# MoE down projection: the low half of the transposed hidden tile is formed on TensorE, with the matmul passes regrouped and a constant table moved to a shorter-lived pool

A Trainium2 kernel in Tile, reviewed for correctness before it was run.

## The reference

~~~python
import jax, jax.numpy as jnp
from jax import lax
import numpy as np
D_MODEL = 1024
BATCH = 1
SEQ = 256
DEPTH = 2
MLA_HEADS = 6
MLA_NOPE = 64
MLA_ROPE = 32
MLA_V = 64
MLA_Q_RANK = 256
MLA_KV_RANK = 128
ATTN_Q_BLOCK = 128
RET_HEADS = 5
RET_DK = 64
RET_DV = 64
RET_CHUNK = 128
MOBA_HEADS = 5
MOBA_DH = 64
MOBA_BLOCK = 256
MOBA_TOPK = 3
MOBA_Q_CHUNK = 64
ROPE_THETA = 10000.0
LN_EPS = 1e-5
RMS_EPS = 1e-6
D_FF = 2816
N_EXPERTS = 8
TOP_K = 2
D_FF_EXPERT = 3584
DN_ALPHA = (2 * DEPTH) ** 0.25
DN_BETA = (8 * DEPTH) ** -0.25
W_MLA_OUT = MLA_HEADS * MLA_V
W_RET_OUT = RET_HEADS * RET_DV
W_MOBA_OUT = MOBA_HEADS * MOBA_DH
MIX_WIDTH = W_MLA_OUT + W_RET_OUT + W_MOBA_OUT
IN_SIZES = (MLA_Q_RANK, MLA_KV_RANK, MLA_ROPE,
            RET_HEADS * RET_DK, RET_HEADS * RET_DK, RET_HEADS * RET_DV, RET_HEADS * RET_DV,
            MOBA_HEADS * MOBA_DH, MOBA_HEADS * MOBA_DH, MOBA_HEADS * MOBA_DH)
D_IN = sum(IN_SIZES)
N_DENSE = (DEPTH + 1) // 2
N_MOE = DEPTH // 2
kernel_name = "hymba_mla_retnet_moba_deepnorm_moe"
def layer_norm(x, g, b):
    xf = x.astype(jnp.float32)
    mu = jnp.mean(xf, -1, keepdims=True)
    var = jnp.mean(jnp.square(xf - mu), -1, keepdims=True)
    return ((xf - mu) * lax.rsqrt(var + LN_EPS) * g.astype(jnp.float32) + b.astype(jnp.float32)).astype(x.dtype)
def rms_norm(x, g):
    xf = x.astype(jnp.float32)
    y = xf * lax.rsqrt(jnp.mean(jnp.square(xf), -1, keepdims=True) + RMS_EPS)
    return (y * g.astype(jnp.float32)).astype(x.dtype)
def rope_tables(n_pos, dim):
    pos = jnp.arange(n_pos, dtype=jnp.float32)
    inv = ROPE_THETA ** (-jnp.arange(0, dim, 2, dtype=jnp.float32) / dim)
    ang = pos[:, None] * inv[None, :]
    return jnp.cos(ang), jnp.sin(ang)
def apply_rope(x, cos, sin):
    shp = (1, cos.shape[0]) + (1,) * (x.ndim - 3) + (cos.shape[1],)
    c = cos.reshape(shp).astype(x.dtype)
    s = sin.reshape(shp).astype(x.dtype)
    x1, x2 = jnp.split(x, 2, axis=-1)
    return jnp.concatenate([x1 * c - x2 * s, x1 * s + x2 * c], axis=-1)
def mla_attention(c_q, c_kv, k_rope, q_norm_g, kv_norm_g, w_uq, w_ukv, cos, sin):
    B, S, _ = c_q.shape
    H, QB = MLA_HEADS, ATTN_Q_BLOCK
    q = (rms_norm(c_q, q_norm_g) @ w_uq).reshape(B, S, H, MLA_NOPE + MLA_ROPE)
    q_nope = q[..., :MLA_NOPE]
    q_pe = apply_rope(q[..., MLA_NOPE:], cos, sin)
    kv = (rms_norm(c_kv, kv_norm_g) @ w_ukv).reshape(B, S, H, MLA_NOPE + MLA_V)
    k_nope, v = kv[..., :MLA_NOPE], kv[..., MLA_NOPE:]
    k_pe = apply_rope(k_rope, cos, sin)
    scale = (MLA_NOPE + MLA_ROPE) ** -0.5
    nq = S // QB
    qn_blocks = q_nope.reshape(B, nq, QB, H, MLA_NOPE).transpose(1, 0, 2, 3, 4)
    qp_blocks = q_pe.reshape(B, nq, QB, H, MLA_ROPE).transpose(1, 0, 2, 3, 4)
    k_pos = jnp.arange(S)
    def block(args):
        qn, qp, start = args
        s = (jnp.einsum('bqhd,bkhd->bhqk', qn, k_nope)
             + jnp.einsum('bqhd,bkd->bhqk', qp, k_pe)).astype(jnp.float32) * scale
        q_pos = start + jnp.arange(QB)
        s = jnp.where(k_pos[None, :] <= q_pos[:, None], s, -jnp.inf)
        p = jax.nn.softmax(s, axis=-1).astype(v.dtype)
        return jnp.einsum('bhqk,bkhd->bqhd', p, v)
    o = lax.map(block, (qn_blocks, qp_blocks, jnp.arange(nq) * QB))
    return o.transpose(1, 0, 2, 3, 4).reshape(B, S, W_MLA_OUT)
def retention(q, k, v, g, cos, sin):
    B, S, _ = q.shape
    H, C = RET_HEADS, RET_CHUNK
    nc = S // C
    f32 = jnp.float32
    q = apply_rope(q.reshape(B, S, H, RET_DK), cos, sin)
    k = apply_rope(k.reshape(B, S, H, RET_DK), cos, sin) * (RET_DK ** -0.5)
    v = v.reshape(B, S, H, RET_DV)
    log_gamma = jnp.log(1.0 - 2.0 ** (-5.0 - jnp.arange(H, dtype=f32)))
    qc = q.reshape(B, nc, C, H, RET_DK)
    kc = k.reshape(B, nc, C, H, RET_DK)
    vc = v.reshape(B, nc, C, H, RET_DV)
    idx = jnp.arange(C, dtype=f32)
    diff = idx[:, None] - idx[None, :]
    decay_in = jnp.where(diff >= 0, jnp.exp(log_gamma[:, None, None] * jnp.maximum(diff, 0.0)), 0.0)
    intra = jnp.einsum('bnihd,bnjhd->bnhij', qc, kc).astype(f32) * decay_in
    o_intra = jnp.einsum('bnhij,bnjhe->bnihe', intra.astype(v.dtype), vc).astype(f32)
    k_decay = jnp.exp(log_gamma[:, None] * (C - 1.0 - idx))
    kv = jnp.einsum('bnjhd,hj,bnjhe->nbhde', kc.astype(f32), k_decay, vc.astype(f32))
    chunk_decay = jnp.exp(log_gamma * C)[None, :, None, None]
    def step(R, kv_n):
        return R * chunk_decay + kv_n, R
    _, R_prev = lax.scan(step, jnp.zeros((B, H, RET_DK, RET_DV), f32), kv)
    q_decay = jnp.exp(log_gamma[:, None] * (idx + 1.0))
    o_cross = jnp.einsum('bnihd,nbhde,hi->bnihe', qc.astype(f32), R_prev, q_decay)
    o = (o_intra + o_cross).reshape(B, S, H, RET_DV)
    mu = jnp.mean(o, -1, keepdims=True)
    var = jnp.mean(jnp.square(o - mu), -1, keepdims=True)
    o = ((o - mu) * lax.rsqrt(var + RMS_EPS)).reshape(B, S, W_RET_OUT)
    return (jax.nn.silu(g.astype(f32)) * o).astype(q.dtype)
def moba_attention(q, k, v):
    B, S, _ = q.shape
    H, dh, BLK, QC = MOBA_HEADS, MOBA_DH, MOBA_BLOCK, MOBA_Q_CHUNK
    f32 = jnp.float32
    nb = -(-S // BLK)
    Sp = nb * BLK
    pad = Sp - S
    def heads(t):
        t = jnp.pad(t.reshape(B, S, H, dh), ((0, 0), (0, pad), (0, 0), (0, 0)))
        return t.transpose(0, 2, 1, 3)
    q, k, v = heads(q), heads(k), heads(v)
    k_blk = k.reshape(B, H, nb, BLK, dh)
    v_blk = v.reshape(B, H, nb, BLK, dh)
    k_mean = jnp.mean(k_blk.astype(f32), axis=3)
    slopes = 2.0 ** (-8.0 * (jnp.arange(H, dtype=f32) + 1.0) / H)
    n_sel = min(MOBA_TOPK, nb - 1)
    scale = dh ** -0.5
    nqc = Sp // QC
    q_chunks = q.reshape(B, H, nqc, QC, dh).transpose(2, 0, 1, 3, 4)
    bi = jnp.arange(B)[:, None, None, None]
    hi = jnp.arange(H)[None, :, None, None]
    blk_off = jnp.arange(BLK)
    def chunk(args):
        qc, start = args
        blk = start // BLK
        q_pos = start + jnp.arange(QC)
        k_own = lax.dynamic_index_in_dim(k_blk, blk, axis=2, keepdims=False)
        v_own = lax.dynamic_index_in_dim(v_blk, blk, axis=2, keepdims=False)
        own_pos = blk * BLK + blk_off
        s_own = (jnp.einsum('bhqd,bhkd->bhqk', qc, k_own).astype(f32) * scale
                 - slopes[:, None, None] * (q_pos[:, None] - own_pos[None, :]).astype(f32))
        s_own = jnp.where(own_pos[None, :] <= q_pos[:, None], s_own, -jnp.inf)
        if n_sel == 0:
            p = jax.nn.softmax(s_own, axis=-1).astype(v.dtype)
            return jnp.einsum('bhqk,bhkd->bhqd', p, v_own)
        gate = jnp.einsum('bhqd,bhnd->bhqn', qc.astype(f32), k_mean)
        gate = jnp.where(jnp.arange(nb) < blk, gate, -jnp.inf)
        _, sel = lax.top_k(gate, n_sel)
        k_sel = k_blk[bi, hi, sel]
        v_sel = v_blk[bi, hi, sel]
        sel_pos = sel[..., None] * BLK + blk_off
        s_sel = (jnp.einsum('bhqd,bhqnkd->bhqnk', qc, k_sel).astype(f32) * scale
                 - slopes[:, None, None, None] * (q_pos[:, None, None] - sel_pos).astype(f32))
        slot_ok = jnp.arange(n_sel) < blk
        s_sel = jnp.where(slot_ok[:, None], s_sel, -jnp.inf)
        s_all = jnp.concatenate([s_sel.reshape(B, H, QC, n_sel * BLK), s_own], axis=-1)
        p = jax.nn.softmax(s_all, axis=-1).astype(v.dtype)
        p_sel = p[..., :n_sel * BLK].reshape(B, H, QC, n_sel, BLK)
        return (jnp.einsum('bhqnk,bhqnkd->bhqd', p_sel, v_sel)
                + jnp.einsum('bhqk,bhkd->bhqd', p[..., n_sel * BLK:], v_own))
    o = lax.map(chunk, (q_chunks, jnp.arange(nqc) * QC))
    o = o.transpose(1, 0, 3, 2, 4).reshape(B, Sp, W_MOBA_OUT)
    return o[:, :S]
def hybrid_mixer(x, w_in, q_norm_g, kv_norm_g, w_uq, w_ukv, beta_mla, beta_moba, w_o,
                 cos_a, sin_a, cos_b, sin_b):
    h = x @ w_in
    splits = [int(s) for s in np.cumsum(IN_SIZES)[:-1]]
    c_q, c_kv, k_rope, rq, rk, rv, rg, mq, mk, mv = jnp.split(h, splits, axis=-1)
    o_a = rms_norm(mla_attention(c_q, c_kv, k_rope, q_norm_g, kv_norm_g, w_uq, w_ukv, cos_a, sin_a), beta_mla)
    o_b = retention(rq, rk, rv, rg, cos_b, sin_b)
    o_c = rms_norm(moba_attention(mq, mk, mv), beta_moba)
    return jnp.concatenate([o_a, o_b, o_c], axis=-1) @ w_o
def swiglu(x, w_gate, w_up, w_down):
    return (jax.nn.silu(x @ w_gate) * (x @ w_up)) @ w_down
def moe_swiglu(x, w_router, w_gate, w_up, w_down):
    B, S, D = x.shape
    xt = x.reshape(B * S, D)
    logits = (xt @ w_router).astype(jnp.float32)
    top_v, top_i = lax.top_k(logits, TOP_K)
    top_w = jax.nn.softmax(top_v, axis=-1)
    gates = jnp.sum(jax.nn.one_hot(top_i, N_EXPERTS, dtype=jnp.float32) * top_w[..., None], axis=1)
    y = jnp.zeros((B * S, D), jnp.float32)
    for e in range(N_EXPERTS):
        y = y + gates[:, e:e + 1] * swiglu(xt, w_gate[e], w_up[e], w_down[e]).astype(jnp.float32)
    return y.astype(x.dtype).reshape(B, S, D)
def setup_inputs(seed: int = 0) -> dict:
    key = jax.random.key(seed)
    ks = jax.random.split(key, 24)
    f32 = jnp.float32
    nrm = lambda k, shp, s: jax.random.normal(k, shp, f32) * s
    x = jax.random.normal(ks[0], (BATCH, SEQ, D_MODEL), f32)
    col_scale = jnp.concatenate([
        jnp.full((s,), DN_BETA if i in (5, 9) else 1.0, f32) for i, s in enumerate(IN_SIZES)])
    w_in = nrm(ks[1], (DEPTH, D_MODEL, D_IN), D_MODEL ** -0.5) * col_scale
    ukv_scale = jnp.tile(jnp.concatenate([jnp.ones((MLA_NOPE,), f32), jnp.full((MLA_V,), DN_BETA, f32)]), MLA_HEADS)
    return {
        "x": x,
        "ln_emb_g": 1.0 + nrm(ks[2], (D_MODEL,), 0.02),
        "ln_emb_b": nrm(ks[3], (D_MODEL,), 0.02),
        "w_in": w_in,
        "q_norm_g": 1.0 + nrm(ks[4], (DEPTH, MLA_Q_RANK), 0.02),
        "kv_norm_g": 1.0 + nrm(ks[5], (DEPTH, MLA_KV_RANK), 0.02),
        "w_uq": nrm(ks[6], (DEPTH, MLA_Q_RANK, MLA_HEADS * (MLA_NOPE + MLA_ROPE)), MLA_Q_RANK ** -0.5),
        "w_ukv": nrm(ks[7], (DEPTH, MLA_KV_RANK, MLA_HEADS * (MLA_NOPE + MLA_V)), MLA_KV_RANK ** -0.5) * ukv_scale,
        "beta_mla": 1.0 + nrm(ks[8], (DEPTH, W_MLA_OUT), 0.02),
        "beta_moba": 1.0 + nrm(ks[9], (DEPTH, W_MOBA_OUT), 0.02),
        "w_o": nrm(ks[10], (DEPTH, MIX_WIDTH, D_MODEL), MIX_WIDTH ** -0.5 * DN_BETA),
        "ln1_g": 1.0 + nrm(ks[11], (DEPTH, D_MODEL), 0.02),
        "ln1_b": nrm(ks[12], (DEPTH, D_MODEL), 0.02),
        "ffn_w_gate": nrm(ks[13], (N_DENSE, D_MODEL, D_FF), D_MODEL ** -0.5 * DN_BETA),
        "ffn_w_up": nrm(ks[14], (N_DENSE, D_MODEL, D_FF), D_MODEL ** -0.5 * DN_BETA),
        "ffn_w_down": nrm(ks[15], (N_DENSE, D_FF, D_MODEL), D_FF ** -0.5 * DN_BETA),
        "router": nrm(ks[16], (N_MOE, D_MODEL, N_EXPERTS), D_MODEL ** -0.5),
        "exp_w_gate": nrm(ks[17], (N_MOE, N_EXPERTS, D_MODEL, D_FF_EXPERT), D_MODEL ** -0.5 * DN_BETA),
        "exp_w_up": nrm(ks[18], (N_MOE, N_EXPERTS, D_MODEL, D_FF_EXPERT), D_MODEL ** -0.5 * DN_BETA),
        "exp_w_down": nrm(ks[19], (N_MOE, N_EXPERTS, D_FF_EXPERT, D_MODEL), D_FF_EXPERT ** -0.5 * DN_BETA),
        "ln2_g": 1.0 + nrm(ks[20], (DEPTH, D_MODEL), 0.02),
        "ln2_b": nrm(ks[21], (DEPTH, D_MODEL), 0.02),
    }
def reference(x, ln_emb_g, ln_emb_b, w_in, q_norm_g, kv_norm_g, w_uq, w_ukv, beta_mla, beta_moba,
              w_o, ln1_g, ln1_b, ffn_w_gate, ffn_w_up, ffn_w_down, router, exp_w_gate, exp_w_up,
              exp_w_down, ln2_g, ln2_b):
    S = x.shape[1]
    cos_a, sin_a = rope_tables(S, MLA_ROPE)
    cos_b, sin_b = rope_tables(S, RET_DK)
    x = layer_norm(x, ln_emb_g, ln_emb_b)
    for l in range(DEPTH):
        mix = hybrid_mixer(x, w_in[l], q_norm_g[l], kv_norm_g[l], w_uq[l], w_ukv[l],
                           beta_mla[l], beta_moba[l], w_o[l], cos_a, sin_a, cos_b, sin_b)
        x = layer_norm(DN_ALPHA * x + mix, ln1_g[l], ln1_b[l])
        if l % 2 == 0:
            j = l // 2
            f = swiglu(x, ffn_w_gate[j], ffn_w_up[j], ffn_w_down[j])
        else:
            j = l // 2
            f = moe_swiglu(x, router[j], exp_w_gate[j], exp_w_up[j], exp_w_down[j])
        x = layer_norm(DN_ALPHA * x + f, ln2_g[l], ln2_b[l])
    return x
_drawn_inputs = setup_inputs
def setup_inputs(seed=0):
    import zlib
    import numpy as np
    out = dict(_drawn_inputs(seed))
    spreads = {}
    factors = {'q_norm_g': 8.0, 'kv_norm_g': 6.28, 'beta_mla': 8.0, 'beta_moba': 8.0}
    for name, (base, spread) in spreads.items():
        noise = np.random.default_rng([zlib.crc32(name.encode()), seed]).standard_normal(out[name].shape)
        drawn = base * np.exp(spread * noise) if base else spread * noise
        out[name] = __import__('jax').numpy.asarray(drawn.astype(out[name].dtype))
    for name, factor in factors.items():
        out[name] = (out[name] * factor).astype(out[name].dtype)
    return out
~~~

## The kernel before

This version passed the check below.

Parts that the change does not touch are left out, as marked.

~~~python
import math
from contextlib import ExitStack
import numpy as np
import concourse.bass as bass
import concourse.tile as tile
from concourse import mybir
from concourse._compat import with_exitstack
F32 = mybir.dt.float32
F32R = mybir.dt.float32r
BF16 = mybir.dt.bfloat16
AF = mybir.ActivationFunctionType
ALU = mybir.AluOpType
AX = mybir.AxisListType
PS = bass.MemoryType.PSUM
P = 128
D = 1024
S = 256
KD = D // P
DEPTH = 2
HA, HB, HC = 6, 5, 5
NOPE, ROPE, DV = 64, 32, 64
D_FF = 2816
NE = 8
FE = 3584
ALPHA = (2 * DEPTH) ** 0.25
LN_EPS = 1e-5
RMS_EPS = 1e-6
NEG = -1.0e30
SPL = 5
WR = (0, 0, 0, 0, 4)
EARLY = 13
WT = (3, 4)
START = (False, True, False, True)
R1, R2 = (0, 3), (0, 5)
WF = 6
HBUF = 3
NEXT = (False, False, True, False)
R3 = (0, 7)
WS = (8,3)
WL = (2, 2)
FENT = ((0, None, 2), (1, None, SPL))
ORDER = (0, 0, 0, 0, 1, 1, 1, 1, 1, 1, 0, 0, 2)
LAST = (7, 6)
HT_N, CHORE_N = 4, 4
W_A = 416
W_R = 320
GU_CH = D_FF // 256
FM = FE // 512
IN_A = 0
IN_QK = IN_A + 8 * W_A
IN_QK4 = IN_QK + 8 * 512
IN_MV = IN_QK4 + 8 * 128
IN_RQ = IN_MV + 8 * W_R
IN_RK = IN_RQ + 8 * W_R
IN_RV = IN_RK + 8 * W_R
IN_RG = IN_RV + 8 * W_R
IN_ALL = IN_RG + 8 * W_R
C_MA = 0
C_AL = C_MA + 256
C_DE = C_AL + HC * 256
C_CS = C_DE + HB * 256
C_CB = C_CS + 256
C_SB = C_CB + 2 * 64
C_ALL = C_SB + 2 * 64
M_ID = 0
M_IO = M_ID + 128
M_E8 = M_IO + 128
M_ALL = M_E8 + 8
V_Q = 0
V_KV = V_Q + 2 * 2
V_BE = V_KV + 2
V_CA = V_BE + 2 * 8
V_SA = V_CA + 2 * 32
V_ALL = V_SA + 2 * 32
@with_exitstack
def trunk(ctx: ExitStack, tc: tile.TileContext, x, consts, mconsts, vecs, lnrows, w_in, w_uq, w_ukv, w_o,
          ffn_gu, ffn_dn, router, e_gate, e_up, e_down, out):
    nc = tc.nc
    cpool = ctx.enter_context(tc.tile_pool(name="cpool", bufs=1))
    raws = ctx.enter_context(tc.tile_pool(name="raws", bufs=ORDER.count(0)))
    small = ctx.enter_context(tc.tile_pool(name="small", bufs=3))
    acc = ctx.enter_context(tc.tile_pool(name="acc", bufs=4, space=PS))
    wps = ctx.enter_context(tc.tile_pool(name="wps", bufs=4, space=PS))
    def bank(pool, name):
        return pool.tile([P, 512], F32, tag="acc" if pool is acc else "wps", name=name)
    mc = cpool.tile([P, M_ALL], F32, name="mc")
    vec = cpool.tile([P, V_ALL], F32, name="vec")
    mhalf = cpool.tile([P, 8], F32, name="mhalf")
    nc.vector.memset(mhalf, -0.5)
    ident = mc[:, M_ID:M_ID + 128]
    rw = cpool.tile([P, KD, NE], F32, name="rw")
    def load(t, src, eng=None):
        (eng or nc.sync).dma_start(t, src)
        return t
    def chunk(src, n, cut=2048, pools=(raws, raws), parts=1):
        segs = []
        def fetch(pool, tag, a, b, w, **kw):
            t = pool.tile([P, w], F32, tag=tag, name="raw", **kw)
# ... lines 99 to 113 left out
    plan = []
    last = [None, None]
    def after(*ins):
        st = ExitStack()
        for i in ins:
# ... lines 119 to 121 left out
    def split(src, n, lo_eng=None, to=None):
        hi, lo = to or [spl[0].tile([P, 1024], F32R, tag=t, name=t) for t in ("whi", "wlo")]
        ins, eng, late = plan.pop(0) if plan else ((), lo_eng, ())
        with after(*ins):
            last[0] = nc.scalar.copy(hi[:, :n], src)
        with after(*ins, *late):
            last[1] = (eng or nc.vector).tensor_tensor(lo[:, :n], src, hi.bitcast(F32)[:, :n], ALU.subtract)
        return hi, lo
    def hold_splits(*steps):
        plan.clear()
        for ins, eng, n, *late in steps:
            plan.extend([(ins, eng, late)] * n)
    def mm3(o, ahi, alo, bhi, blo, start, stop):
        nc.tensor.matmul(o, ahi, bhi, start=start, stop=False)
        nc.tensor.matmul(o, ahi, blo, start=False, stop=False)
        return nc.tensor.matmul(o, alo, bhi, start=False, stop=stop)
    def transpose(o, src):
        nc.tensor.transpose(o, src, ident)
    def rpow(o, src, n):
        nc.gpsimd.tensor_tensor(o, src, mhalf[:, :n], ALU.pow)
    def ln_half(r, n, s):
        if n == 0:
            nc.gpsimd.tensor_scalar(s[:, 2:3], s[:, 0:1], -1.0 / 512, None, ALU.mult)
        jk = wps.tile([P, 512], F32, tag="wps", name="jk")
        nc.scalar.activation(jk, r[:, n * 512:(n + 1) * 512], AF.Square, bias=s[:, 2:3], accum_out=s[:, 3 + n:4 + n])
    def ln_sum(r, src, ps, s, scale=ALPHA, halves=(0, 1)):
        for n in halves:
            cs = slice(n * 512, (n + 1) * 512)
            nc.vector.scalar_tensor_tensor(r[:, cs], src[:, cs], scale, ps[n], ALU.mult, ALU.add, accum_out=s[:, n:n + 1])
            ln_half(r, n, s)
# ... lines 152 to 158 left out
    def ln_norm(r, s, gb, t, o, pool=False):
# ... lines 160 to 170 left out
        return pw, nm
    def keep_warm(b, rhs, n, lhs=ident):
        for i in range(n):
            nc.tensor.matmul(b[:, 0:256], lhs, rhs[:, 0:256], start=True, stop=True)
# ... lines 175 to 181 left out
    def split_T(pts, tt, xhi, xlo, *wait):
        t_ = slice(tt * P, (tt + 1) * P)
        with after(*wait):
            for q in range(2):
                ks = slice(4 * q, 4 * q + 4)
# ... lines 187 to 190 left out
    def mixer(l, pool, poolb, cst, xhi, xlo, xres, raw, rest):
        qs = [slice(tt * P, (tt + 1) * P) for tt in range(2)]
        def kx(k, tt):
            return xhi[:, k, qs[tt]], xlo[:, k, qs[tt]]
        def proj_tok(off, n, post, kq=2, tt_outer=False, raw=None, rest=None):
            raw = chunk(w_in[l, :, off:off + 8 * n], 8 * n, 4 * n if kq < 3 else 6 * n) if raw is None else raw
            bs = [bank(acc, "pj") for _ in range(2)]
# ... lines 198 to 215 left out
            for tt in range(2):
                post(tt, bs[tt])
        def proj_feat(off, nt, kq, post):
            n = nt * P
            raw = chunk(w_in[l, :, off:off + 8 * n], 8 * n)
# ... lines 221 to 232 left out
        cn = pool.tile([P, 2, 416], F32, tag="cn", name="cn")
        kp = pool.tile([P, 2, 128], F32, tag="kp", name="kp")
        nc.gpsimd.memset(kp, 0.0)
        def post_A(tt, ps):
            ss = small.tile([P, 2], F32, tag="ss", name="ss")
            jk = pool.tile([P, D], BF16, tag="oa", name="jk")
            nc.scalar.activation(jk[:, 0:256], ps[:, 0:256], AF.Square, accum_out=ss[:, 0:1])
            nc.scalar.activation(jk[:, 256:384], ps[:, 256:384], AF.Square, accum_out=ss[:, 1:2])
            ms = small.tile([P, 2], F32, tag="ms", name="ms")
            nc.vector.tensor_scalar(ms[:, 0:1], ss[:, 0:1], 1.0 / 256, RMS_EPS, ALU.mult, ALU.add)
            nc.vector.tensor_scalar(ms[:, 1:2], ss[:, 1:2], 1.0 / 128, RMS_EPS, ALU.mult, ALU.add)
            rs = small.tile([P, 2], F32, tag="rs2", name="rs2")
# ... lines 245 to 249 left out
            t1 = small.tile([P, 32], F32, tag="kr1", name="kr1", bufs=1)
            t2 = small.tile([P, 32], F32, tag="kr2", name="kr2", bufs=1)
# ... lines 252 to 257 left out
        mqk = pool.tile([P, 5, 256], F32, tag="mqk", name="mqk")
        mk4 = pool.tile([64, 256], F32, tag="mk4", name="mk4")
# ... lines 260 to 274 left out
        mv = pool.tile([P, 2, W_R], F32, tag="mv_", name="mv_")
# ... lines 276 to 278 left out
        cT = [pool.tile([P, 3, 256], F32R, tag="cqT" + x, name="cT") for x in "hl"]
# ... lines 280 to 294 left out
        kT = poolb.tile([P, HA, 256], F32, tag="kT", name="kT")
        nc.scalar.copy(kT[64:128, :, :], b2[64:128, 256:512].unsqueeze(1).to_broadcast([64, HA, 256]))
        qT = poolb.tile([P, HA, 256], F32, tag="qT", name="qT")
# ... lines 298 to 313 left out
        va = pool.tile([P, 2, 384], F32, tag="va", name="va")
# ... lines 315 to 326 left out
        def softmax_head(h, qT_, kT_, vt, tab, scale, og):
# ... lines 328 to 330 left out
            sm = pool.tile([P, 384], F32, tag="sm", name="sm", bufs=HBUF)
            pr = pool.tile([P, 384], F32, tag="pr", name="pr", bufs=HBUF)
            mx = small.tile([P, 2], F32, tag="mx", name="mx")
            nb = small.tile([P, 2], F32, tag="nb", name="nb")
            su = small.tile([P, 2], F32, tag="su", name="su")
            ri = small.tile([P, 2], F32, tag="ri", name="ri")
# ... lines 337 to 348 left out
            pT = pool.tile([P, 384], F32, tag="pTs", name="pTs", bufs=HBUF)
# ... lines 350 to 355 left out
        mix = [cpool.tile([P, D], F32, tag="r", name="mix", bufs=2) for _ in range(2)]
        def rms_group(og, W, moff):
            for tt in range(2):
                ov = og[:, tt].rearrange("p h d -> p (h d)")
                ss = small.tile([P, 1], F32, tag="ssg", name="ssg")
                jk = pool.tile([P, 384], F32, tag="sm", name="jk", bufs=HBUF)
                nc.scalar.activation(jk[:, :W], ov, AF.Square, accum_out=ss)
                ms = small.tile([P, 1], F32, tag="msg", name="msg")
                nc.vector.tensor_scalar(ms, ss, 1.0 / W, RMS_EPS, ALU.mult, ALU.add)
                rs = small.tile([P, 1], F32, tag="rsg", name="rsg")
                rpow(rs, ms, 1)
                nc.vector.tensor_scalar_mul(mix[tt][:, moff:moff + W], ov, rs)
        def pair(t, base_q, last):
            def f(h):
                if h == 4:
# ... lines 371 to 376 left out
        rqk = pool.tile([P, 2, 640], F32, tag="uq", name="rqk")
        def rope(tt, ps, off):
# ... lines 379 to 381 left out
            t12 = pool.tile([P, 2, 5, 64], F32, tag="cn", name="rt", bufs=1)
# ... lines 383 to 392 left out
        oc = pool.tile([P, 2, HC, 64], F32, tag="oc", name="oc")
# ... lines 394 to 396 left out
        oa = pool.tile([P, 2, HA, 64], F32, tag="oa", name="oa")
# ... lines 398 to 400 left out
        rT = pool.tile([P, 5, 256], F32, tag="mqk", name="rT")
        rk4 = pool.tile([64, 256], F32, tag="mk4", name="rk4")
# ... lines 403 to 415 left out
        rv = pool.tile([P, 2, W_R], F32, tag="mv_", name="rv")
        proj_tok(IN_RV, W_R, lambda tt, ps: nc.scalar.copy(rv[:, tt, :], ps[:, :W_R]), kq=3)
        rg = pool.tile([P, 2, W_R], F32, tag="cqTh", name="rg")
# ... lines 419 to 422 left out
        ob_ = pool.tile([P, 2, HB, 64], F32, tag="oc", name="ob_")
        gmv = pool.tile([P, 2, HB, 2], F32, tag="gmv", name="gmv")
        for h in range(HB):
# ... lines 426 to 428 left out
            pT = pool.tile([P, 384], F32, tag="pTs", name="pTs", bufs=HBUF)
# ... lines 430 to 433 left out
            for tt in range(2):
                st = small.tile([P, 6], F32, tag="gst", name="gst", bufs=2)
                nc.vector.bn_stats(st, ob_[:, tt, h, :])
                nc.vector.bn_aggr(gmv[:, tt, h, :], st)
        for tt in range(2):
            ve = small.tile([P, 5], F32, tag="gve", name="gve")
            nc.vector.tensor_scalar_add(ve, gmv[:, tt, :, 1], RMS_EPS)
            rs = small.tile([P, 5], F32, tag="grs", name="grs")
# ... lines 442 to 447 left out
    def mixer_out(l, pool, mix, xres):
        qs = [slice(tt * P, (tt + 1) * P) for tt in range(2)]
        mhi = pool.tile([P, KD, S], F32R, tag="qT", name="mhi")
        mlo = pool.tile([P, KD, S], F32R, tag="kT", name="mlo")
        def turn(ks, tt, *wait):
            with after(*wait):
                pt = bank(wps, "mt")
                for j, k in enumerate(ks):
# ... lines 456 to 478 left out
    def residual(ob, xres):
        o = []
        for tt in range(2):
            r = cpool.tile([P, D], F32, tag="r", name="r", bufs=2)
            sums = small.tile([P, 10], F32, tag="sums", name="sums")
# ... lines 484 to 486 left out
    def ffn(pool, xhi, xlo, xres, nxt):
        hts = [[None, None] for _ in range(2)]
        def hh_t(x, j):
            if hts[x][j // 11] is None:
                hts[x][j // 11] = pool.tile([P, 11, S], F32R, tag="h%s%d" % (("hi", "lo")[x], j // 11), name="ht")
            return hts[x][j // 11][:, j % 11, :]
        ob = [[bank(acc, "fo") for _ in range(2)] for _ in range(2)]
        def gu(c):
# ... lines 495 to 507 left out
            for j in range(2):
                sg = pool.tile([P, 256], F32, tag="sg", name="sg", bufs=2)
                nc.scalar.activation(sg, bs[j][:, 0:256], AF.Silu)
                hh = pool.tile([P, 256], F32, tag="hh", name="hh", bufs=2)
                nc.vector.tensor_tensor(hh, bs[j][:, 256:512], sg, ALU.mult)
                nc.scalar.copy(hh_t(0, 2 * c + j), hh)
                nc.vector.tensor_tensor(hh_t(1, 2 * c + j), hh, hh_t(0, 2 * c + j).bitcast(F32), ALU.subtract)
        draw = {}
        def down(js, then=None):
            sp = {}
            for j in js:
                c = j // 4
                if c not in draw:
                    nj = min(4, 22 - 4 * c)
                    draw[c] = chunk(ffn_dn[:, 4096 * c:4096 * c + 1024 * nj], 1024 * nj)
                sp[j] = split(draw[c](j % 4 * D, D), D)
            for tt in range(2):
                t_ = slice(tt * P, (tt + 1) * P)
                for n in range(2):
                    for j in js:
                        cs = slice(n * 512, n * 512 + 512)
                        mm3(ob[tt][n], hh_t(0, j)[:, t_], hh_t(1, j)[:, t_], sp[j][0][:, cs], sp[j][1][:, cs], j == 0, j == 21)
                    if then:
                        then(tt, n)
        for c in range(GU_CH):
            gu(c)
            if c >= 2 and c % 2 == 0:
                for j in range(4 * (c // 2 - 1), 4 * (c // 2)):
                    if j < 18:
                        down([j])
        o = []
        def then(tt, n):
            if n == 0:
                r = cpool.tile([P, D], F32, tag="r", name="r", bufs=2)
                sums = small.tile([P, 10], F32, tag="sums", name="sums")
# ... lines 543 to 550 left out
    def moe(pool, raws2, raws3, r, gb, rw):
# ... lines 552 to 561 left out
        def sm8(name, n=NE, dt=F32):
            return pool.tile([P, 2, n], dt, tag=name, name=name)
        def hh_t():
            return pool.tile([P, 512], F32, tag="hh", name="hh", bufs=2)
        s0, s1, sel, posm, gates = sm8("s0"), sm8("s1"), sm8("sel", NE, BF16), sm8("posm"), sm8("gates")
        v0, v1 = sm8("v0", 1), sm8("v1", 1)
        e8 = mc[:, M_E8:M_E8 + 8]
        lint = pool.tile([P, NE], mybir.dt.int32, tag="lint", name="lint")
        posds = []
        fold = pool.tile([P, P], F32R, tag="fold", name="fold")
        fo = fold.rearrange("p (a b) -> p a b", b=2)
        nc.gpsimd.memset(fold.bitcast(F32), 0.0)
        nc.gpsimd.tensor_copy(fo[:, :, 0], ident.rearrange("p (a b) -> p a b", b=2)[:, :, 1])
        iota = mc[:, M_IO:M_IO + 128]
        uo = pool.tile([P, 512], F32, tag="fl", name="uo")
        ub = uo[:, 256:384].bitcast(BF16)
        utb, onb = ub[:, 0:P], ub[:, P:2 * P]
        nc.gpsimd.memset(onb, 1.0)
        for tt in range(2):
            ln_stats(r[tt][1])
        lgs = []
        for tt in range(2):
            x1 = ya[tt]
            pw, nm = ln_norm(*r[tt], gb, t0[:, tt], x1)
            if tt == 0:
                nc.vector.tensor_tensor(uo[:, 0:P], ident, iota, ALU.mult)
                nc.vector.tensor_reduce(uo[:, P:P + 1], uo[:, 0:P], AX.X, ALU.add)
                nc.vector.tensor_scalar(utb, iota, uo[:, P:P + 1], None, ALU.is_gt)
            lt = bank(acc, "lgp")
            for q in range(2):
# ... lines 592 to 595 left out
                xt = hh_t()
                i1 = nc.scalar.copy(xt, pt)
                for j in range(4):
                    k = 4 * q + j
                    nc.tensor.matmul(lt[0:NE, 0:P], rw[:, k, :], xt[:, j * P:(j + 1) * P], start=(k == 0), stop=(k == 7))
            lts = pool.tile([NE, P], F32, tag=("pm", "pTm")[tt], name="lts")
            nc.vector.tensor_copy(lts, lt[0:NE, 0:P])
            lp = bank(acc, "lp")
            nc.tensor.matmul(lp[:, 0:NE], lts, ident[0:NE, 0:NE], start=True, stop=True)
            lg = pool.tile([P, NE], F32, tag="lg", name="lg", bufs=2)
            ip = nc.vector.tensor_copy(lg, lp[:, 0:NE])
            lgs.append(lg)
        with after(nm):
            for tt in range(2):
                nc.scalar.copy(xth[:, tt, :], ya[tt])
                nc.vector.tensor_tensor(xtl[:, tt, :], ya[tt], xth[:, tt, :].bitcast(F32), ALU.subtract)
        for tt in range(2):
            lg = lgs[tt]
            def top(src, v, nm):
                nc.vector.tensor_reduce(v[:, tt], src, AX.X, ALU.max)
                eq = pool.tile([P, NE], F32, tag=nm + "e", name="eq", bufs=2)
                nc.vector.scalar_tensor_tensor(eq, src, v[:, tt], e8, ALU.is_equal, ALU.mult)
                m = pool.tile([P, 1], F32, tag=nm + "m", name="m", bufs=2)
# ... lines 619 to 622 left out
            l2 = pool.tile([P, NE], F32, tag="l2", name="l2", bufs=2)
# ... lines 624 to 627 left out
        pc = bank(acc, "pc")
        with after(ip):
            keep_warm(pc, ya[0], WR[4])
            nc.tensor.matmul(pc[:, 0:8], utb, sel[:, 0], start=True, stop=False)
            nc.tensor.matmul(pc[:, 8:16], onb, sel[:, 0], start=False, stop=False)
            nc.tensor.matmul(pc[:, 16:24], onb, sel[:, 0], start=False, stop=False)
            nc.tensor.matmul(pc[:, 8:16], utb, sel[:, 1], start=False, stop=False)
            nc.tensor.matmul(pc[:, 16:24], onb, sel[:, 1], start=False, stop=True)
        nc.vector.scalar_tensor_tensor(posm, sel, -1000.0, pc[:, 0:16].rearrange("p (a b) -> p a b", b=8), ALU.mult, ALU.add)
        wk = x3(F32R, "wk", (P, 2048))
        def gather(pr):
            pm = pool.tile([P, 2, 256], F32R, tag="pm", name="pm")
# ... lines 640 to 645 left out
            xgs = [pool.tile([P, KD, P, 2], F32R, tag="xg", name="xg", bufs=3) for j in range(2)]
# ... lines 647 to 669 left out
        def counts():
            cmax = pool.tile([P, 1], F32, tag="cmax", name="cmax")
            nc.vector.tensor_reduce(cmax, pc[:, 16:24], AX.X, ALU.max)
            cint = pool.tile([P, 1], mybir.dt.int32, tag="cint", name="cint")
# ... lines 674 to 692 left out
        def gather2(pr, pm):
            gs = pool.tile([P, 2], F32, tag="gs", name="gs")
            pT = pool.tile([P, 2, 2, P], F32R, tag="pTm", name="pTm")
# ... lines 696 to 701 left out
            def one(j):
                b = bank(acc, "gsb")
                def products():
                    for tt in range(2):
                        nc.tensor.matmul(b[:, 256:264], pmf[:, tt, j * P:(j + 1) * P], gates[:, tt, :], start=(tt == 0), stop=False)
                    for tt in range(2):
                        nc.tensor.matmul(b[:, tt * P:(tt + 1) * P], pmf[:, tt, j * P:(j + 1) * P], ident, start=False, stop=(tt == 1))
                def copies():
                    nc.scalar.copy(gs[:, j:j + 1], b[:, 256 + 2 * pr + j:257 + 2 * pr + j])
                    nc.scalar.copy(pT[:, j, :, :], b[:, 0:256].rearrange("p (a b) -> p a b", b=P))
                return products, copies
            return one
        later = []
        def defer(n, fn):
            if n:
                later.append([n, fn])
# ... lines 718 to 721 left out
        def step():
            points[0] += 1
            if chores and chores[0][0] <= points[0]:
                return chores.pop(0)[1]()
            return (lambda: None), (lambda: None)
        def msplit(raw, o, halves=False, before=None):
            t = [spl[0].tile([P, 2048], F32R, tag=x, name=x) for x in ("whi", "wlo")]
            n = 1024 if halves else 2048
            for c in range(0, 2048, n):
                if before:
                    before((o + c) // 1024)
                split(raw(o + c, n), n, nc.vector, [x[:, c:c + n] for x in t])
                dve[0] = last[1]
                for q in list(later):
                    q[0] -= n // 1024
                    if q[0] <= 0:
                        later.remove(q)
                        with after(last[0], last[1]):
                            q[1]()
            return t
        dve = [None]
        few = [None] * NE
        def load_few(e):
            few[e] = nc.tensor.value_load(lint[0:1, e:e + 1], min_val=0, max_val=64)
        def either(e, heavy, light):
            products, then = step()
            with tc.If(few[e] == 0) as cmp:
                heavy()
                products()
            with cmp.Else():
                light()
                products()
            defer(CHORE_N, then)
        def fold_in(b, fl):
            if fl:
                nc.tensor.matmul(b, fold, fl[0], start=False, stop=True, skip_group_check=True)
        def gate_up(e, m, xg, part=None, mid=None):
            hh = hh_t()
            bs = [bank(wps, "eg") for _ in range(2)]
            dyn = few[e] is not None
            if part:
                part(0)
            fls = [[], []]
            def copy_for_fold(g):
                with after(last[0]):
                    fls[g].append(pool.tile([P, 512], F32R, tag="fl", name="fl"))
                    nc.scalar.copy(fls[g][0], bs[g])
            for g, w in enumerate((e_gate, e_up)):
                raw = mchunk(w[e, m], 2 if g == 1 and (e, m) == LAST else 1)
                sp = []
                def four(q):
                    halves = (e, m) == (0, 0) or g == 1 and (e, m) == LAST
                    sp.append(msplit(raw, q * 2048, halves, (lambda i: i < 3 and part(i + 1)) if part and g == 0 else None))
                def heavy(ks=range(KD)):
                    for k in ks:
                        cs = slice(k % 4 * 512, k % 4 * 512 + 512)
                        mm3(bs[g], xg[:, k, :, 0], xg[:, k, :, 1], sp[k // 4][0][:, cs], sp[k // 4][1][:, cs], k == 0, k == 7)
                def light():
                    for k in range(KD):
                        if g == 1 and k == 6:
                            fold_in(bs[0], fls[0])
                        cs = slice(k % 4 * 512, k % 4 * 512 + 512)
                        x2 = xg[:, k, 0:64, :].rearrange("p a b -> p (a b)")
                        nc.tensor.matmul(bs[g], x2, sp[k // 4][0][:, cs], start=(k == 0), stop=False)
                        nc.tensor.matmul(bs[g], x2, sp[k // 4][1][:, cs], start=False, stop=(k == 7))
                if dyn:
                    four(0)
                    four(1)
                    either(e, heavy, light)
                else:
                    for q in range(2):
                        four(q)
                        heavy(range(4 * q, 4 * q + 4))
                    products, then = step()
                    products()
                    defer(CHORE_N, then)
                if dyn:
                    if g == 0 or (e, m) != LAST:
                        defer(4, lambda g=g: copy_for_fold(g))
                    else:
                        copy_for_fold(g)
                if g == 0:
                    if mid:
                        mid()
                    def silu():
                        with after(last[0]):
                            nc.scalar.activation(hh, bs[0], AF.Silu)
                    defer(7 if dyn else 4, silu)
            def mult():
                with after(dve[0]):
                    return nc.vector.tensor_tensor(hh, bs[1], hh, ALU.mult)
            if e == 0 and m == 0:
                mult()
            elif (e, m) != LAST:
                defer(7 if dyn else 4, mult)
            return hh, (lambda: fold_in(bs[1], fls[1])), mult
        turned = [None]
        def turn(hh, n, o=0):
            b = bank(acc, "ht")
            for j in range(4):
                transpose(b[:, j * P:(j + 1) * P], hh[:, j * P:(j + 1) * P])
            ht = wk[:, o:o + 1024].rearrange("p (a b c) -> p a b c", b=2, c=P)
            def halves():
                bv = b.rearrange("p (a b) -> p a b", b=P)
                with after(last[0]):
                    nc.scalar.copy(ht[:, :, 0], bv)
                with after(dve[0]):
                    turned[0] = nc.vector.tensor_tensor(ht[:, :, 1], bv, ht[:, :, 0].bitcast(F32), ALU.subtract)
            if n:
                defer(n, halves)
            else:
                halves()
            return ht
        def down(e, m, ht, yb, fold_up=None, fe=None, hook=None):
            parts = 2 if e == NE - 1 and m >= FM - 2 else 1
            raw = mchunk(e_down[e, m], parts)
            sp = []
            def order(js):
                jn = [(j, n) for j in js for n in range(2)]
                return sorted(jn, key=lambda x: x[1]) if (e, m) == (NE - 1, FM - 1) else jn
            def heavy(js=range(4)):
                for j, n in order(js):
                    cs = slice(j % 2 * D + n * 512, j % 2 * D + n * 512 + 512)
                    mm3(yb[n], ht[:, j, 0], ht[:, j, 1], sp[j // 2][0][:, cs], sp[j // 2][1][:, cs], m == 0 and j == 0, m == FM - 1 and j == 3)
            def light():
                for j, n in order(range(4)):
                    if (j, n) == (3, 0) and fold_up and fe == e:
                        fold_up()
                    h2 = ht[:, j].rearrange("p a b -> p (a b)")[:, 0:256:2]
                    for i in range(2):
                        nc.tensor.matmul(yb[n], h2, sp[j // 2][i][:, j % 2 * D + n * 512:j % 2 * D + n * 512 + 512],
                                         start=(m == 0 and j == 0 and i == 0), stop=(m == FM - 1 and j == 3 and i == 1))
            if few[e] is not None:
                sp.extend(msplit(raw, q * 2048, parts > 1) for q in range(2))
                either(e, heavy, light)
            else:
                for q in range(2):
                    sp.append(msplit(raw, q * 2048, parts > 1))
                    heavy((2 * q, 2 * q + 1))
                products, then = step()
                products()
                defer(CHORE_N, then)
            if fold_up and fe != e and few[fe] is not None:
                with tc.If(few[fe] != 0):
                    fold_up()
            if hook:
                hook()
        def scaled(n, yb, gs, y):
            nc.scalar.activation(y[0], yb[n], AF.Copy, scale=gs)
            nc.vector.scalar_tensor_tensor(y[1], yb[n], gs, y[0].bitcast(F32), ALU.mult, ALU.subtract)
        def scatter(n, tt, y, pT, last=False):
            b = bank(acc, "sc")
            def products():
                nc.tensor.matmul(b, pT[:, tt, :], y[0], start=True, stop=False)
                nc.tensor.matmul(b, pT[:, tt, :], y[1], start=False, stop=True)
            def add():
                if last:
                    ln_sum(ya[tt], ya[tt], {n: b}, fsums[tt], 1.0, (n,))
                else:
                    cs = slice(n * 512, (n + 1) * 512)
                    nc.vector.tensor_tensor(ya[tt][:, cs], ya[tt][:, cs], b, ALU.add)
            return products, add
        def ln_rows_bc2():
            o = pool.tile([P, 2, D], F32, tag="xg", name="gb", bufs=3)
            rows = pool.tile([1, 2, D], F32, tag="xg", name="row", bufs=3)
            for n in range(2):
                load(rows[:, n], lnrows[8 + n:9 + n, :])
                nc.gpsimd.partition_broadcast(o[:, n], rows[:, n])
            return [o[:, n] for n in range(2)]
        def overflow():
            cnt = nc.values_load(cint[0:1, 0:1], min_val=0, max_val=S)
            with tc.If(cnt > P):
                wf = raws3.tile([P, 2048], F32, tag="raw", name="wf")
                with tc.For_i(0, NE) as e:
                    pc2 = pool.tile([P, 2, 1], F32, tag="pc2", name="pc2")
                    nc.vector.tensor_copy(pc2, posm[:, :, bass.ds(e, 1)])
                    gc2 = pool.tile([P, 2, 1], F32, tag="gc2", name="gc2")
                    nc.vector.tensor_copy(gc2, gates[:, :, bass.ds(e, 1)])
                    nc.vector.tensor_scalar_add(pc2, pc2, -float(P))
                    pmT = pool.tile([P, 2, 2, P], F32, tag="pm", name="pm2")
# ... lines 902 to 904 left out
                    gs = pool.tile([P, 2], F32, tag="gs2", name="gs2")
# ... lines 906 to 961 left out
        fsums = [small.tile([P, 10], F32, tag="sums", name="sums") for _ in range(2)]
        yb = {}
        ht = [None]
        def finish(e, m, ht, fold_up=None, fe=None, hook=None):
# ... lines 966 to 968 left out
            if m == FM - 1:
# ... lines 970 to 978 left out
                else:
                    yt = pool.tile([P, 2, 2, 512], F32R, tag="xg", name="ys", bufs=3)
# ... lines 981 to 994 left out
        def prepare_gather(pr):
# ... lines 996 to 999 left out
            chores.extend((0, lambda i=i: half[pr][3](i // 2, i % 2)) for i in range(1, 8))
        for e in range(NE):
            pr = e // 2
            for m in range(FM):
                if m == 2 and e % 2 == 0:
                    prepare_scatter(pr)
                if m == 2 and e % 2 == 1 and e < NE - 1:
                    prepare_gather(pr + 1)
                def mid():
                    if prev is not None:
                        ht[0] = turn(prev[2], HT_N)
                hh, fold_up, mult = gate_up(e, m, half[pr][1][e % 2], half[0][2] if e == 0 and m == 0 else None, mid)
                if e == 0 and m == 0:
                    cint = counts()
                    weights()
                    for tt in range(2):
                        nc.scalar.activation(ya[tt], ya[tt], AF.Copy, scale=ALPHA)
                if prev is not None:
                    h2 = [ht[0]]
                    def hook():
                        i = mult()
# ... lines 1021 to 1023 left out
                        keep_warm(kw, mc, WL[1])
                        hold_splits(((), None, 2), ((), None, 1, i), ((), None, 1, turned[0]))
                    finish(*prev[:2], ht[0], fold_up, e, hook if (e, m) == LAST else None)
                if m == 3 and e == NE - 1:
                    gb = ln_rows_bc2()
                if m == 3 and e < NE - 1:
                    load_few(e + 1)
                prev = (e, m, hh)
# ... lines 1032 to 1036 left out
        for tt in range(2):
            s, t = st[tt], t1[:, tt]
            ln_stats(s, nc.vector)
            nc.vector.tensor_scalar(s[:, 8:9], s[:, 4:5], 1.0 / D, s[:, 7:8], ALU.mult, ALU.add)
            nc.gpsimd.tensor_tensor(s[:, 9:10], s[:, 8:9], mhalf[:, :1], ALU.pow)
            nc.vector.scalar_tensor_tensor(t, ya[tt], s[:, 5:6], g, ALU.add, ALU.mult)
        for tt in range(2):
            for n in range(2):
                cs = slice(n * 512, (n + 1) * 512)
                nc.vector.scalar_tensor_tensor(ya[tt][:, cs], t1[:, tt][:, cs], st[tt][:, 9:10], b[:, cs], ALU.mult, ALU.add)
        return ya
    x3p = ctx.enter_context(tc.tile_pool(name="x3p", bufs=3))
    def x3(dt, name, shape=(P, KD, S)):
        return x3p.tile(list(shape), dt, tag="x3", name=name)
    def gb_load(i):
        t = x3(F32, "gb", (P, 2, D))
        return [load(t[:, n, :], lnrows[2 * i + n:2 * i + n + 1, :].partition_broadcast(P)) for n in range(2)]
    with tc.tile_pool(name="spl", bufs=SPL, reuse_waits="tile") as spl[0], \
            tc.tile_pool(name="pre", bufs=1, reuse_waits="tile") as pre:
        cst = pre.tile([P, C_ALL], F32, name="cst")
        gb = None
        r = None
        def win_a(l):
            return chunk(w_in[l, :, IN_A:IN_A + 8 * W_A], 8 * W_A, 4 * W_A, parts=2)
        class Enter:
            def __init__(self, gb):
                self.gb, self.xres, self.pts = gb, [], []
            def norm(self, r):
                ln_stats(r[1])
                tt = len(self.xres)
                xr = pre.tile([P, D], F32, tag="xr%d" % tt, name="xr")
                self.xres.append(xr)
                return ln_norm(*r, self.gb, xr, xr)[1]
            def turn(self, warm=0, late=False, wait=()):
                tt = len(self.pts)
                if tt == 0:
                    self.x = x3(F32R, "xhi"), x3(F32R, "xlo")
                with after(*wait):
                    self.pts.append(to_T(self.xres[tt], self.xres[0], warm))
                if not late:
# ... lines 1077 to 1082 left out
        def start(mp):
            z = mp.tile([P, 256], F32, tag="mk4", name="z")
            nc.gpsimd.memset(z, 0.0)
            keep_warm(bank(wps, "kw"), z, WS[0], z[:, 0:P])
            xin = [cpool.tile([P, D], F32, tag="r", name="r", bufs=2) for _ in range(2)]
            load(xin[0], x[0:P, :])
            load(ident, mconsts[:, M_ID:M_ID + 128])
            rows = load(x3(F32, "rows", (P, 2, D))[0:1], lnrows[0:2, :].rearrange("(o a) b -> o a b", o=1))
            load(xin[1], x[P:S, :])
            ones = mp.tile([1, P], F32, tag="ones", name="ones")
            nc.gpsimd.memset(ones, 1.0)
            tg = x3(F32, "gb", (P, 2, D))
            t = [tg[:, n, :] for n in range(2)]
            gb = []
            for i in range(4):
                cs = slice(i % 2 * 512, i % 2 * 512 + 512)
                gb.append(bank(acc, "gbp"))
                nc.tensor.matmul(gb[i], ones, rows[:, i // 2, cs], start=True, stop=True)
                nc.scalar.copy(t[i // 2][:, cs], gb[i])
            raw = win_a(0)
            load(vec, vecs)
            load(rw, router)
            xhi, xlo = x3(F32R, "xhi"), x3(F32R, "xlo")
            xres = []
            def stats(tt):
                st = small.tile([P, 2, 6], F32, tag="xst", name="xst", bufs=2)
                mv = small.tile([P, 4], F32, tag="xmv", name="xmv", bufs=2)
                for n in range(2):
                    nc.vector.bn_stats(st[:, n, :], xin[tt][:, n * 512:(n + 1) * 512])
                nc.vector.bn_aggr(mv[:, 0:2], st)
                nc.gpsimd.tensor_scalar_add(mv[:, 2:3], mv[:, 1:2], LN_EPS)
                rpow(mv[:, 3:4], mv[:, 2:3], 1)
                return mv
            def norm(tt, mv):
                xr = pre.tile([P, D], F32, tag="xr%d" % tt, name="xr")
# ... lines 1118 to 1125 left out
            def second(i):
                xr = pre.tile([P, D], F32, tag="xr1", name="xr")
# ... lines 1128 to 1145 left out
        for l in range(DEPTH):
            with tc.tile_pool(name="mixb%d" % l, bufs=1, reuse_waits="tile") as mpb:
              with tc.tile_pool(name="mix%d" % l, bufs=1, reuse_waits="tile") as mp:
# ... lines 1149 to 1158 left out
            if l == 0:
                with tc.tile_pool(name="ffn", bufs=1, reuse_waits="tile") as fp:
# ... lines 1161 to 1168 left out
    with tc.tile_pool(name="spl2", bufs=3, reuse_waits="tile") as spl[0], \
            tc.tile_pool(name="moe", bufs=1, reuse_waits="tile") as mp, tc.tile_pool(name="raws3", bufs=ORDER.count(2), reuse_waits="tile") as raws3, \
            tc.tile_pool(name="raws2", bufs=ORDER.count(1), reuse_waits="tile") as raws2:
# ... lines 1172 to 1257 left out
def kernel(**inputs):
# ... lines 1259 to 1262 left out
    for name, a in _layout({k: np.asarray(v) for k, v in inputs.items()}).items():
        a = np.ascontiguousarray(a)
        arrays["in_" + name] = a
        args.append(nc.dram_tensor("in_" + name, a.shape, mybir.dt.from_np(a.dtype), kind="ExternalInput").ap())
    args.append(nc.dram_tensor("out_0", (1, S, D), F32, kind="ExternalOutput").ap())
# ... lines 1268 to 1272 left out
~~~

## The change

The change takes the subtraction that forms the low half of the transposed expert activations off VectorE. After ScalarE copies the rounded high half out of the transpose bank, a matmul with a negated identity `nid` adds `-hi` to that bank, and a deferred ScalarE copy reads the remainder out as the low half. `down` now runs its products pass by pass, with those that need the low half last, so that the copy has time to finish. Moving `vec` from `cpool` to `pre` frees SBUF for `nid` in the MoE phase.

~~~diff
--- before.py
+++ after.py
@@ -83,9 +83,8 @@
     wps = ctx.enter_context(tc.tile_pool(name="wps", bufs=4, space=PS))
     def bank(pool, name):
         return pool.tile([P, 512], F32, tag="acc" if pool is acc else "wps", name=name)
     mc = cpool.tile([P, M_ALL], F32, name="mc")
-    vec = cpool.tile([P, V_ALL], F32, name="vec")
     mhalf = cpool.tile([P, 8], F32, name="mhalf")
     nc.vector.memset(mhalf, -0.5)
     ident = mc[:, M_ID:M_ID + 128]
     rw = cpool.tile([P, KD, NE], F32, name="rw")
@@ -571,8 +570,10 @@
         fold = pool.tile([P, P], F32R, tag="fold", name="fold")
         fo = fold.rearrange("p (a b) -> p a b", b=2)
         nc.gpsimd.memset(fold.bitcast(F32), 0.0)
         nc.gpsimd.tensor_copy(fo[:, :, 0], ident.rearrange("p (a b) -> p a b", b=2)[:, :, 1])
+        nid = pool.tile([P, P], F32R, tag="nid", name="nid")
+        nc.gpsimd.tensor_scalar(nid, ident, -1.0, None, ALU.mult)
         iota = mc[:, M_IO:M_IO + 128]
         uo = pool.tile([P, 512], F32, tag="fl", name="uo")
         ub = uo[:, 256:384].bitcast(BF16)
         utb, onb = ub[:, 0:P], ub[:, P:2 * P]
@@ -742,15 +743,19 @@
         dve = [None]
         few = [None] * NE
         def load_few(e):
             few[e] = nc.tensor.value_load(lint[0:1, e:e + 1], min_val=0, max_val=64)
-        def either(e, heavy, light):
+        def either(e, heavy, light, off=None):
             products, then = step()
             with tc.If(few[e] == 0) as cmp:
                 heavy()
+                if off:
+                    off()
                 products()
             with cmp.Else():
                 light()
+                if off:
+                    off()
                 products()
             defer(CHORE_N, then)
         def fold_in(b, fl):
             if fl:
@@ -783,16 +788,25 @@
                         cs = slice(k % 4 * 512, k % 4 * 512 + 512)
                         x2 = xg[:, k, 0:64, :].rearrange("p a b -> p (a b)")
                         nc.tensor.matmul(bs[g], x2, sp[k // 4][0][:, cs], start=(k == 0), stop=False)
                         nc.tensor.matmul(bs[g], x2, sp[k // 4][1][:, cs], start=False, stop=(k == 7))
+                off = None
+                if g == 1 and turned[1]:
+                    off, lo_copy = turned[1]
                 if dyn:
                     four(0)
                     four(1)
-                    either(e, heavy, light)
+                    if off:
+                        defer(4, lo_copy)
+                    either(e, heavy, light, off)
                 else:
                     for q in range(2):
                         four(q)
+                        if q and off:
+                            defer(4, lo_copy)
                         heavy(range(4 * q, 4 * q + 4))
+                    if off:
+                        off()
                     products, then = step()
                     products()
                     defer(CHORE_N, then)
                 if dyn:
@@ -814,9 +828,9 @@
                 mult()
             elif (e, m) != LAST:
                 defer(7 if dyn else 4, mult)
             return hh, (lambda: fold_in(bs[1], fls[1])), mult
-        turned = [None]
+        turned = [None, None]
         def turn(hh, n, o=0):
             b = bank(acc, "ht")
             for j in range(4):
                 transpose(b[:, j * P:(j + 1) * P], hh[:, j * P:(j + 1) * P])
@@ -824,12 +838,20 @@
             def halves():
                 bv = b.rearrange("p (a b) -> p a b", b=P)
                 with after(last[0]):
                     nc.scalar.copy(ht[:, :, 0], bv)
+                if n:
+                    return
                 with after(dve[0]):
                     turned[0] = nc.vector.tensor_tensor(ht[:, :, 1], bv, ht[:, :, 0].bitcast(F32), ALU.subtract)
+            def off():
+                nc.tensor.matmul(b, nid, ht[:, :, 0], start=False, stop=True, skip_group_check=True)
+            def lo_copy():
+                with after(last[0]):
+                    nc.scalar.copy(ht[:, :, 1], b.rearrange("p (a b) -> p a b", b=P))
             if n:
                 defer(n, halves)
+                turned[1] = off, lo_copy
             else:
                 halves()
             return ht
         def down(e, m, ht, yb, fold_up=None, fe=None, hook=None):
@@ -839,11 +861,17 @@
             def order(js):
                 jn = [(j, n) for j in js for n in range(2)]
                 return sorted(jn, key=lambda x: x[1]) if (e, m) == (NE - 1, FM - 1) else jn
             def heavy(js=range(4)):
-                for j, n in order(js):
-                    cs = slice(j % 2 * D + n * 512, j % 2 * D + n * 512 + 512)
-                    mm3(yb[n], ht[:, j, 0], ht[:, j, 1], sp[j // 2][0][:, cs], sp[j // 2][1][:, cs], m == 0 and j == 0, m == FM - 1 and j == 3)
+                last_one = (e, m) == (NE - 1, FM - 1)
+                for n in range(2) if last_one else (None,):
+                    for q in sorted({j // 2 for j in js}):
+                        jn = [(j, x) for j in js if j // 2 == q for x in ((n,) if last_one else range(2))]
+                        for p, (a, i) in enumerate(((0, 0), (0, 1), (1, 0))):
+                            for j, x in jn:
+                                cs = slice(j % 2 * D + x * 512, j % 2 * D + x * 512 + 512)
+                                nc.tensor.matmul(yb[x], ht[:, j, a], sp[q][i][:, cs], start=(m == 0 and j == 0 and p == 0),
+                                                 stop=(m == FM - 1 and j == 3 and p == 2))
             def light():
                 for j, n in order(range(4)):
                     if (j, n) == (3, 0) and fold_up and fe == e:
                         fold_up()
@@ -1053,8 +1081,9 @@
         return [load(t[:, n, :], lnrows[2 * i + n:2 * i + n + 1, :].partition_broadcast(P)) for n in range(2)]
     with tc.tile_pool(name="spl", bufs=SPL, reuse_waits="tile") as spl[0], \
             tc.tile_pool(name="pre", bufs=1, reuse_waits="tile") as pre:
         cst = pre.tile([P, C_ALL], F32, name="cst")
+        vec = pre.tile([P, V_ALL], F32, name="vec")
         gb = None
         r = None
         def win_a(l):
             return chunk(w_in[l, :, IN_A:IN_A + 8 * W_A], 8 * W_A, 4 * W_A, parts=2)
~~~

## The check

The check is the build for the chip, then a run in the instruction-level simulator with its race detector on. The run must end, and the outputs must be finite and agree with the reference within bounds. The ways it can end:

A. it passes
B. a data race: two accesses to the same memory (SBUF, PSUM or DRAM) that nothing orders, a PSUM bank conflict among them
C. a semaphore race: a wait that different increments can meet, or an increment or clear that is not ordered with a wait and can change what the wait sees
D. deadlock or hang: instructions wait on each other for ever, whether the build finds the cycle, the simulator stops, or the run times out
E. NaN or inf turns up in an output or on the way
F. wrong values: finite, but they differ from the reference by more than the check allows
G. a read of memory that was never written or still holds another tile's data, or an access out of bounds
H. the build refuses the kernel: no space, an operand or instruction that the hardware rules do not allow, or a check of the builder such as low-precision accumulation
I. the chip stops the program with an error

## The review, before the run

**Low half of `ht`, the place that deserves the least trust.**
- Its writer is `lo_copy`, and its readers are the `(1, 0)` pass of `heavy` and all of `light`. Tile orders accesses by the order in which the code emits them, so `lo_copy` must be emitted before its readers.
- In `gate_up` with `g == 1`, `halves` was deferred by 4 in `mid`. Each `msplit` subtracts 2, so `halves` is emitted at the end of `four(1)`, before `off()`. That part holds.
- `defer(4, lo_copy)` follows `four(1)`, so the counter still stands at 4 when `finish` calls `down`.
- When `few[e]` is set, `down` emits both `msplit` calls before `either`. The counter goes 4, 2, 0 and `lo_copy` precedes `heavy` and `light`. Safe.
- When `few[e] is None`, `down` emits `msplit(q=0)` (4 to 2), then `heavy((0, 1))`, then `msplit(q=1)` (2 to 0, `lo_copy`), then `heavy((2, 3))`.
- The first `heavy` therefore reads `ht[:, 0, 1]` and `ht[:, 1, 1]` before `lo_copy` is emitted. Putting the pass last does not help, because it is last only within its own `q`.
- `load_few(e + 1)` never sets `few[0]`, so all seven `down` calls of expert 0 take this branch.
- On the first, `(0, 0)`, only the high slices of `wk[:, 0:1024]` have been written in the visible code. `wk` comes from the three-slot `x3` rotation, so its low slices still hold an earlier tile's bytes. The simulator refuses that read.
- Later trips would read the previous trip's low half. The old code wrote both halves inside `halves`, before `down`.

**Written bits of the transpose bank.**
- `turn` issues four transposes into four 128-column ranges of one bank, then `off` accumulates over all 512 columns with `start=False`.
- The Trainium skill's PSUM page says a start matmul clears the written bits of the whole 2 KiB bank in the quadrants it writes. It also says an fp32 transpose sets the bits of its own outputs.
- If each `nc.tensor.transpose` carries the start flag, which no line here overrides, only columns 384 to 511 remain marked after the fourth.
- `off` would then overwrite columns 0 to 383 with `-hi`. For three of the four `j`, `hi*whi + hi*wlo - hi*whi` nearly cancels, giving grossly wrong values. This shows only at the final comparison, after the refused read.
- `skip_group_check=True` silences the group check here.

**Bank ordering.** The ScalarE read of `b`, the PE write in `off` and the second ScalarE read are emitted in that order on a tracked tile, so no race is visible. The bank lives longer: two `yb` banks, the transpose bank and one chore bank make four, which fits `bufs=4`. Expert boundaries are partly hidden.

**`off` in both arms of `If`/`Else`.** It is emitted once per arm, so it executes once. Fine.

**`turned`.** `mid` refreshes `turned[1]` before each `g == 1` use. `turned[0]` is now set only on the `n == 0` path. `hook` needs it, and the hidden lines before `hold_splits` appear to make that call.

**`heavy` regrouping.** Start falls on `m == 0, j == 0, p == 0` for each `x`, which covers the full 512 columns of `yb[x]`. The last `q` ends with `j == 3, p == 2` as stop. Correct.

**`vec` and `nid`.** `vec` holds 150 floats and `nid` 128, so space in the MoE phase does not grow. The visible use of `vec` is inside the lifetime of `pre`. Negating the identity is exact.

**Shapes.** `off` pairs a 2-D output `[P, 512]` with a 3-D moving operand `[P, 4, 128]`. The element counts agree, and a strict builder check is a small risk.

Chances: A 4%, B 1%, C 1%, D 3%, E 4%, F 27%, G 54%, H 5%, I 1%.

Forecast: G

## The result

The version read memory that it had not written, or went out of bounds.

~~~text
RuntimeError: Attempt to read data for sbuf tensor wk_5053 (id: 777) accessed memory that's potentially conflicting with
  - t0_4909 (line 1078, id: 745)
~~~

## Why

**The fault.** Expert 0's down projection reads the low half of the transposed hidden tile before the copy that writes it has been emitted.

The old `halves` wrote both `ht[:, :, 0]` and `ht[:, :, 1]` before `down` was called. The new one returns early under `if n:`. With `HT_N = 4`, the low half now comes only from `lo_copy`, queued by `defer(4, lo_copy)`.

**Order of events, counted out for the first `down`, `(e, m) = (0, 0)`.** It is called after `gate_up(0, 1)`.

1. After the `g == 0` matmuls, `mid` calls `turn`, which queues `halves` with count 4.
2. For `g == 1`, `four(0)` and `four(1)` each take 2 off. `halves` is emitted and writes only the high slices of `wk[:, 0:1024]`.
3. `defer(4, lo_copy)` is queued, then `heavy` and `off()` are emitted.
4. `down` takes its `else` branch. `msplit(raw, 0)` brings `lo_copy` from 4 to 2.
5. `heavy((0, 1))` is emitted. Its `(1, 0)` pass reads `ht[:, 0, 1]` and `ht[:, 1, 1]`.
6. Only the second `msplit` brings the count to 0 and emits `lo_copy`.

At step 5 nothing has written those slices. Placing the low pass last does not help, because `heavy` orders passes within one `q` and this branch calls it once per `q`.

**The message.** `wk` comes from `x3`, whose pool has three rotating slots. The message places `t0` at line 1078. Counting back from the last hunk header, whose first line is 1081 of the new file, that is the `return x3p.tile(...)` line in `x3`. So the unwritten bytes of `wk` still belonged to `t0` in the same slot, and the read was refused.

**Later trips.** The remaining six `down` calls of expert 0 have the same order. They would read the previous trip's low half for `j = 0, 1`. Tile would order `lo_copy` after that read instead of before it. Calls with `few[e]` set do not have this fault, because both `msplit` calls come before `either`.

**Smallest repair (not run).** No repair is shown. Change both `defer(4, lo_copy)` to `defer(2, lo_copy)`.

- The first `msplit` in `down` then brings the count to 0, so `lo_copy` is emitted before the first `heavy`.
- `off()` is still emitted earlier, inside `gate_up`.
- Both places need the change: `gate_up(1, 0)` takes the `dyn` path, but the `down` that follows is `(0, 6)`, a static one.

This restores the true order of write and read, at the price of less time to hide the copy. Clearing `wk` beforehand would only silence the check and leave wrong low halves.

**Not part of this fault.** The move of `vec`, the tile `nid` and the `off` argument of `either` play no part in it.

**Not settled.** The message names tiles, not the instruction. The link to `heavy` is by elimination: every other visible read of `wk` is of bytes already written.

It is also open whether `off` adds or overwrites. The Trainium skill's PSUM page says a start matmul clears the written bits of the whole bank in the quadrants it writes. If each of the four transposes carries that flag, `off` would overwrite three of the four blocks with `-hi`. The run stopped before any comparison, so the repair above may leave wrong values.

## On a chip

It would do harm: by the code's order, the first `down` would multiply leftover bytes of `t0` into expert 0's sums, and later trips would use the previous block's low half, giving wrong numbers. That rests on the code and the tool message; nothing shown was run on a chip.

## The review in hindsight

The review named the fault and the letter. The deciding step was to carry the deferred count through both branches of `down`: "`down` emits `msplit(q=0)` (4 to 2), then `heavy((0, 1))`, then `msplit(q=1)` (2 to 0, `lo_copy`), then `heavy((2, 3))`". It did not accept the pass-last regrouping as protection, noting that the pass "is last only within its own `q`".

It then tied the unwritten slices to the slot rotation: "its low slices still hold an earlier tile's bytes". The message bears this out with `t0` as the earlier tile.

That expert 0 takes the static branch was inferred from `load_few(e + 1)` alone, with some lines left out. The result agrees with it.

The second suspicion, the written bits of the transpose bank, was rightly ranked after this one in time. The run neither confirms nor refutes it.

## What to carry to other kernels

When a write is moved into a queue that is drained by counts, carry the count with real numbers through every caller, and check that the write is emitted before its first reader in each branch. A branch that interleaves splits and matmuls drains the queue at other points than one that does all its splits first. Putting off one of two writes that used to be emitted together leaves part of a rotated slot unwritten for longer, and the simulator refuses a read of bytes that an earlier tile still holds.
